# A change to a kernel

A Trainium2 kernel in raw Bass. Each change is traced through the code before it is run; then its result is given, and at the end why.

## The inputs

From the reference program:

~~~python
D_MODEL = 1024
BATCH = 1
SEQ = 1024
DEPTH = 1
HEAD_DIM = 64
BLOCK = 128
WINDOW = 128
A_Q_HEADS = 8
A_KV_HEADS = 2
A_GROUP = A_Q_HEADS // A_KV_HEADS
B_HEADS = 8
N_BRANCHES = 2
ROPE_THETA = 10000.0
RMS_EPS = 1e-6
_ffn_raw = (8 * D_MODEL + 2) // 3
D_FF = ((_ffn_raw + 255) // 256) * 256
A_Q_W = A_Q_HEADS * HEAD_DIM
A_KV_W = A_KV_HEADS * HEAD_DIM
B_W = B_HEADS * HEAD_DIM
GATE_W = N_BRANCHES * D_MODEL
IN_SPLITS = [A_Q_W, A_KV_W, A_KV_W, B_W, B_W, B_W, B_HEADS, GATE_W]
IN_OFFSETS = list(np.cumsum(IN_SPLITS)[:-1])
IN_W = int(sum(IN_SPLITS))
N_ADA = 6
kernel_name = "hybrid_swa_sink_fox_gated_block"
_drawn_inputs = setup_inputs
def setup_inputs(seed: int = 0) -> dict:
    key = jax.random.key(seed)
    ks = jax.random.split(key, 20)
    f32 = jnp.float32
    nrm = lambda k, shape, s: jax.random.normal(k, shape, f32) * s
    x = nrm(ks[0], (BATCH, SEQ, D_MODEL), 1.0)
    c = nrm(ks[1], (BATCH, D_MODEL), 1.0)
    positions = jnp.broadcast_to(jnp.arange(SEQ, dtype=jnp.int32), (BATCH, SEQ))
    w_ada = nrm(ks[2], (DEPTH, D_MODEL, N_ADA * D_MODEL), 0.5 * D_MODEL ** -0.5)
    b_ada = nrm(ks[3], (DEPTH, N_ADA * D_MODEL), 0.01)
    g_pre_mix = 1.0 + nrm(ks[4], (DEPTH, D_MODEL), 0.05)
    g_post_mix = 1.0 + nrm(ks[5], (DEPTH, D_MODEL), 0.05)
    w_in = nrm(ks[6], (DEPTH, D_MODEL, IN_W), D_MODEL ** -0.5)
    b_f = 1.0 + nrm(ks[7], (DEPTH, B_HEADS), 0.1)
    sinks = nrm(ks[8], (DEPTH, A_Q_HEADS), 0.5)
    w_branch_a = nrm(ks[9], (DEPTH, A_Q_W, D_MODEL), A_Q_W ** -0.5)
    w_branch_b = nrm(ks[10], (DEPTH, B_W, D_MODEL), B_W ** -0.5)
    w_out = nrm(ks[11], (DEPTH, D_MODEL, D_MODEL), D_MODEL ** -0.5)
    g_pre_ffn = 1.0 + nrm(ks[12], (DEPTH, D_MODEL), 0.05)
    g_post_ffn = 1.0 + nrm(ks[13], (DEPTH, D_MODEL), 0.05)
    w_ffn_in = nrm(ks[14], (DEPTH, D_MODEL, 2 * D_FF), D_MODEL ** -0.5)
    w_ffn_out = nrm(ks[15], (DEPTH, D_FF, D_MODEL), D_FF ** -0.5)
    return {"x": x, "c": c, "positions": positions, "w_ada": w_ada, "b_ada": b_ada,
            "g_pre_mix": g_pre_mix, "g_post_mix": g_post_mix, "w_in": w_in, "b_f": b_f,
            "sinks": sinks, "w_branch_a": w_branch_a, "w_branch_b": w_branch_b,
            "w_out": w_out, "g_pre_ffn": g_pre_ffn, "g_post_ffn": g_post_ffn,
            "w_ffn_in": w_ffn_in, "w_ffn_out": w_ffn_out}
def setup_inputs(seed=0):
    import zlib
    import numpy as np
    out = dict(_drawn_inputs(seed))
    spreads = {}
    factors = {'b_ada': 3.299, 'b_f': 4.09, 'sinks': 8.0, 'g_post_ffn': 2.702}
    for name, (base, spread) in spreads.items():
        noise = np.random.default_rng([zlib.crc32(name.encode()), seed]).standard_normal(out[name].shape)
        drawn = base * np.exp(spread * noise) if base else spread * noise
        out[name] = __import__('jax').numpy.asarray(drawn.astype(out[name].dtype))
    for name, factor in factors.items():
        out[name] = (out[name] * factor).astype(out[name].dtype)
    return out
~~~

## The kernel

This version passes the check below. Parts that the changes do not touch are left out, as marked.

~~~python
from contextlib import ExitStack
import math
import concourse.bass as bass
from concourse import mybir
F32 = mybir.dt.float32
F32R = mybir.dt.float32r
BF16 = mybir.dt.bfloat16
I32 = mybir.dt.int32
ALU = mybir.AluOpType
ACT = mybir.ActivationFunctionType
P = 128
HALF = 64
NT = 512
# ... lines 14 to 21 left out
def hybrid_layer(nc, x, c, positions, w_ada, b_ada, g_pre_mix, g_post_mix, w_in, b_f, sinks,
                 w_branch_a, w_branch_b, w_out, g_pre_ffn, g_post_ffn, w_ffn_in, w_ffn_out,
                 inv_freq, out):
    S, D = x.shape[1], x.shape[2]
    NTOK = S // P
    KD = D // P
    CH = S // NT
    FT = w_ffn_out.shape[1] // P
    DFF = FT * P
    HD = HALF
    A_Q, A_KV, B_H = sinks.shape[1], 2, b_f.shape[1]
# ... lines 33 to 41 left out
    WV = VB_W + B_H + VA_W
    VB_1 = 5 * HD
    F_AT = VB_W - VB_1
    VA_AT = F_AT + B_H
    SM = 1.0 / math.sqrt(HD)
    assert (S, D, HD, VB_W, A_Q, B_H) == (1024, 1024, 64, 512, 8, 8)
# ... lines 48 to 53 stand in the diff
        return nc.alloc_sbuf_tensor_at(name, shape, dt, offset=base + off)
    cursor = [0]
    def small(name, shape, dt=F32):
        size = 2 if dt == BF16 else 4
# ... lines 58 to 69 left out
    adac = small("adac", [P, 48])
    a_mix = small("a_mix", [P, KD])
    a_ffn = small("a_ffn", [P, KD])
# ... lines 73 to 93 left out
    P_END = (cursor[0] + 63) // 64 * 64
    H0 = P_END
    W0 = H0 + 64 * KB
    R0 = W0 + 24 * KB
    R_SIZE = nc.sbuf_usable_end - base - R0
    assert R_SIZE >= int(128.5 * KB), R_SIZE
    act_hl = [at(f"act_{s}", H0 + i * 32 * KB, [P, KD, S], F32R) for i, s in enumerate(("hi", "lo"))]
    wraw = at("wraw", W0, [P, 2, KD, P])
    w_hl = [at(f"w_{s}", W0 + (1 + i) * 8 * KB, [P, 2, KD, P], F32R) for i, s in enumerate(("hi", "lo"))]
    CS = 72 * KB + 8 * KD * WV
# ... lines 104 to 142 left out
    sg = at("sg", R0 + CS, [P, 4, NT])
    adaraw = at("adaraw", R0 + CS - 8 * KB, [P, 2, KD, P])
    ACC = 6
    ada_acc2 = at("ada_acc2", R0 + 32 * KB, [P, ACC, P])
    grow = at("grow", R0 + CS, [P, 2, D])
    woraw = at("woraw", R0 + CS + 8 * KB, [P, 2, D])
    wo_at = [R0 + (40 + 8 * k) * KB for k in range(4)] + [R0 + 8 * k * KB for k in range(4)]
    wo_hl = [[at(f"wo_{s}{k}", o + 4 * i * KB, [P, D], F32R) for i, s in enumerate(("hi", "lo"))]
             for k, o in enumerate(wo_at)]
    xr = at("xr", R0 + CS + 8 * KB, [P, 2, D])
    x1 = at("x1", R0 + 72 * KB, [P, 2, D])
    xn = at("xn", R0 + 80 * KB, [P, 4, D])
    htmp2 = at("htmp2", R0 + 96 * KB, [P, 2, NT])
# ... lines 156 to 168 stand in the diff
             for n, o in enumerate(ah_at)]
    x1r = at("x1r", H0 + 36 * KB, [P, 4, D])
    fin = at("fin", H0 + 52 * KB, [P, 2, D])
    junk3 = at("junk3", H0 + 60 * KB, [P, D])
    A_T, B_P = 2 * NTOK, 4
# ... lines 174 to 195 left out
    def banks(r):
        is_a, _, i = score_parts(r)
# ... lines 198 to 208 left out
    def group_cols(gp):
        is_a, _, g, _, kb = group_parts(gp)
# ... lines 211 to 220 left out
    N_PROJ = len(chunks)
# ... lines 222 to 234 left out
    def chunk_dst(j):
        n, ch = chunks[j]
        cols = slice(ch * NT, (ch + 1) * NT)
# ... lines 238 to 256 left out
    for pb in range(B_P):
        first = 14 + 4 * pb if pb < B_P - 1 else N_PROJ
        for nth, counts in enumerate(PAIR_FILL):
            gap = step0(pb) + PAIR_EVAC[pb == B_P - 1][nth]
            made = 0
# ... lines 262 to 272 left out
    oa_step = {step0(B_P - 1) + k: f for f, k in enumerate((7, 9, 11, 14))}
# ... lines 274 to 278 left out
    N_ATT = 13
    N_BR = 3 * KD
    N_FF = N_ATT + N_BR
    N_ADA = 4 * KD
    def h_bank(g):
        return g % 4 if g < 2 * KD else 2 + g % 2
# ... lines 285 to 290 stand in the diff
        half, j = divmod(m - SLOTS, FT)
        if j < FT - HELD:
            eng.wait_ge(slot_used, (FT - HELD) * half + j + 1)
# ... lines 294 to 300 left out
    with ExitStack() as ctx:
        PS = ctx.enter_context(nc.psum_tensor("PS", [P, 8, NT], F32))
        def sem(name):
            return ctx.enter_context(nc.semaphore(name))
# ... lines 305 to 309 left out
        w_in_s = [sem("w_in_s0"), sem("w_in_s1")]
# ... lines 311 to 316 left out
        xt_ready, h_hi, h_tmp, h_lo = sem("xt_ready"), sem("h_hi"), sem("h_tmp"), sem("h_lo")
        ssq_ok, var_ok, rms_ok, rstd_ok, xn_ok = (sem("ssq_ok"), sem("var_ok"), sem("rms_ok"), sem("rstd_ok"),
                                                  sem("xn_ok"))
# ... lines 320 to 324 left out
        w_hi_ok, w_split = sem("w_hi_ok"), sem("w_split")
# ... lines 326 to 340 left out
        xr_in = [sem("xr_in0"), sem("xr_in1")]
        x1_out = [sem("x1_out0"), sem("x1_out1")]
        y_ready, y_sq, y_var, y_rms = sem("y_ready"), sem("y_sq"), sem("y_var"), sem("y_rms")
# ... lines 344 to 355 stand in the diff
        w_ada_v = w_ada[0].rearrange("(k p) n -> p k n", p=P)
        w_out_v = w_out[0].rearrange("(k p) n -> k p n", p=P)
        w_a_v = w_branch_a[0].rearrange("(f g d) n -> f d g n", f=2, d=HD)
        w_b_v = w_branch_b[0].rearrange("(k p) n -> p k n", p=P)
        w_fi_v = w_ffn_in[0].rearrange("(k p) n -> p k n", p=P)
# ... lines 361 to 363 left out
        UNIT = 48
        @block.sync
        def _(sp):
# ... lines 367 to 380 left out
            def load_unit(n):
                if n >= 2:
                    sp.wait_ge(w_split, n - 1)
                if n == 1:
                    sp.dma_start(wraw[:, n % 2], w_in_v[:, :, C_KA:C_KA + P]).then_inc(w_in_s[n % 2], UNIT)
                elif n < 5:
                    for f, col in enumerate((C_QA + UNIT_PAIR[n] * HD, C_QA + (UNIT_PAIR[n] + 4) * HD)):
                        sp.dma_start(wraw[:, n % 2, :, f * HD:(f + 1) * HD],
                                     w_in_v[:, :, col:col + HD]).then_inc(w_in_s[n % 2], 16 + 16 * f)
                else:
                    col = (C_KB, C_QB)[(n - 5) % 2] + (n - 5) // 2 * P
                    sp.dma_start(wraw[:, n % 2], w_in_v[:, :, col:col + P]).then_inc(w_in_s[n % 2], UNIT)
            def load_forget(pb):
                if pb == 0:
                    sp.wait_ge(cum_taken, CH)
# ... lines 396 to 410 left out
            def load_gate_unit(n):
                q, r = divmod(n - N_ATT, 3)
                slot, col = n % 2, (q % 4) * 2 * P
                sp.wait_ge(w_split, n - 1)
# ... lines 415 to 471 left out
            for n in (N_FF, N_FF + 1):
                sp.wait_ge(w_split, n - 1)
                col = (n - N_FF) * DFF
                sp.dma_start(wraw[:, n % 2], w_fi_v[:, :, col:col + P]).then_inc(w_in_s[n % 2], UNIT)
# ... lines 476 to 479 left out
                sp.dma_start(xr[:, t], x_v[t]).then_inc(xr_in[t], 16)
            for t in range(NTOK):
                sp.wait_ge(x1_ok, t + 1)
# ... lines 483 to 514 stand in the diff
                sp.wait_ge(done[i], 2 * 16 * (NTOK // 2))
        @block.gpsimd
        def _(pool):
            step = [0]
# ... lines 519 to 547 left out
            def split_unit(slot, loads, n, att=False):
                pool.wait_ge(w_in_s[slot], loads)
                if not att:
                    take_wait()
                pool.tensor_copy(w_hl[0][:, slot], wraw[:, slot]).then_inc(w_hi_ok, 1)
                pool.wait_ge(w_hi_ok, n + 1)
                pool.tensor_tensor(w_hl[1][:, slot], wraw[:, slot], w_hl[0][:, slot].bitcast(F32), ALU.subtract)\
                    .then_inc(w_split, 1)
# ... lines 556 to 564 left out
            def split_outputs(f, raw, hl, loaded, hi_ok, split):
                pool.wait_ge(loaded, 16 * 4)
                pool.tensor_copy(hl[0][:, f], raw[:, f]).then_inc(hi_ok, 1)
                pool.wait_ge(hi_ok, f + 1)
                pool.tensor_tensor(hl[1][:, f], raw[:, f], hl[0][:, f].bitcast(F32), ALU.subtract).then_inc(split, 1)
            def rope_chunk(j):
                a, b = rope_ab[rope_slot(j)]
                hi, lo = chunk_dst(j)
                pool.wait_ge(proj_taken, j + 1)
                pool.tensor_tensor(a[:, :], a[:, :], b[:, :], ALU.add).then_inc(rope_sum, 1)
                pool.wait_ge(rope_sum, j + 1)
                pool.tensor_copy(hi, a[:, :]).then_inc(rope_hi, 1)
                pool.wait_ge(rope_hi, j + 1)
                pool.tensor_tensor(lo, a[:, :], hi.bitcast(F32), ALU.subtract).then_inc(rope_done, 1)
            def normalise(r):
                is_a, _, i = score_parts(r)
# ... lines 581 to 608 left out
            for n in range(16, N_FF):
# ... lines 610 to 612 left out
                if n in (28, 31, 34, 36):
                    k = (28, 31, 34, 36).index(n)
                    pool.wait_ge(wo_hi_ok, k + 1)
                    pool.tensor_tensor(wo_hl[k][1][:, :], woraw[:, k % 2], wo_hl[k][0][:, :].bitcast(F32), ALU.subtract)\
                        .then_inc(wo_early, 1)
            for n, last_use, count in ((N_FF, g_ready, gates_of(8)), (N_FF + 1, br_ready, 32)):
                pool.wait_ge(last_use, count)
                split_unit(n % 2, UNIT * (n // 2 + 1), n)
            for g in range(2 * KD, 4 * KD):
# ... lines 622 to 643 stand in the diff
                                   ALU.subtract).then_inc(w2_split, 1)
        @block.scalar
        def _(act):
            def norm_rows(half):
# ... lines 648 to 657 left out
                ins.then_inc(xn_ok, 1)
            def h_hi_part(g, scale, shift):
                act.wait_ge(xt_ready, g + 1)
# ... lines 661 to 663 left out
            def v_hi_part(t):
# ... lines 665 to 667 left out
                nc.scalar.activation(vb_hl[:, t, 5:B_H, 0, :], PS[:, va_bank(t), 0:F_AT].rearrange("p (h d) -> p h d", d=HD),
                                     ACT.Copy).then_inc(v_hi_ok, 1)
                act.wait_ge(v_ready, 2 * t + 2)
                nc.scalar.activation(vb_hl[:, t, 0:5, 0, :], PS[:, 5 + t % 2, 0:VB_1].rearrange("p (h d) -> p h d", d=HD),
                                     ACT.Copy).then_inc(v_hi_ok, 1)
# ... lines 673 to 681 left out
            def wv_hi_part(k):
                act.wait_ge(wv_in[k], 32)
                nc.scalar.activation(wv_hl[0][:, k], wvraw[:, k], ACT.Copy).then_inc(wv_hi_ok, 1)
            norm_rows(0)
            for i in range(2):
                act.wait_ge(row_ready, i + 1)
                nc.scalar.activation(adarow[:, i], PS[0:1, 6 + i], ACT.Copy).then_inc(row_ok, 1)
# ... lines 689 to 790 left out
            def gate(q, j):
# ... lines 792 to 794 left out
            def wo_hi(k):
                act.wait_ge(wo_in[k % 2], 16 * (k // 2 + 1))
                nc.scalar.activation(wo_hl[k][0][:, :], woraw[:, k % 2], ACT.Copy).then_inc(wo_hi_ok, 1)
            def merged_hi(k, half):
                cols = slice(half * NT, (half + 1) * NT)
                act.wait_ge(merged_ok, 2 * k + half + 1)
                nc.scalar.activation(act_hl[0][:, k, cols], merged[:, k, cols], ACT.Copy).then_inc(m_hi_ok, 1)
# ... lines 802 to 819 left out
            for i in range(2):
                for hb in range(2):
                    act.wait_ge(grow_ready, 2 * i + hb + 1)
                    nc.scalar.activation(grow[:, i, hb * NT:(hb + 1) * NT], PS[:, 6 + hb], ACT.Copy).then_inc(grow_ok, 1)
# ... lines 824 to 842 left out
            for kind, t in MIX_ORDER:
                if kind == "residual":
                    y_squares(t)
                elif kind == "norm":
                    x1_squares(t)
                else:
                    for k in range(KD):
# ... lines 850 to 876 stand in the diff
                for hb in range(2):
                    act.wait_ge(z_ready, 2 * t + hb + 1)
                    if t > 0 or hb > 0:
# ... lines 880 to 884 left out
            for m in range(FT + SLOTS - HELD):
# ... lines 886 to 888 left out
            for m in range(FT + SLOTS - HELD, DOWN):
# ... lines 890 to 893 left out
        def _(dve):
# ... lines 895 to 899 left out
            nc.vector.memset(credit[:, 1:2], 0.0).then_inc(ff_ok, 4)
            def norm_var(half):
                cols = slice(4 * half, 4 * half + 4)
                dve.wait_ge(ssq_ok, 4 * half + 4)
                nc.vector.tensor_scalar(var[:, cols], ssq[:, cols], 1.0 / D, EPS, ALU.mult, ALU.add).then_inc(var_ok, 1)
# ... lines 905 to 972 left out
            def rope_products(j, parts=range(5)):
                bank, ch = chunk_bank(j), chunks[j][1]
# ... lines 975 to 1101 left out
            for gp in range(FIRST, NG + 1):
# ... lines 1103 to 1112 left out
                for j in evac_at[gp]:
# ... lines 1114 to 1117 left out
                    elif j < N_PROJ:
                        dve.wait_ge(proj_hi, j - N_ROPE + 1)
                        hi, lo = chunk_dst(j)
# ... lines 1121 to 1188 left out
            def residual(t):
                b = y_bank(t)
                dve.wait_ge(y_sq, t + 1)
                nc.vector.tensor_scalar(var[:, 8 + t:9 + t], ssq[:, 8 + t:9 + t], 1.0 / D, EPS, ALU.mult, ALU.add).then_inc(y_var, 1)
# ... lines 1193 to 1196 left out
                if t >= 2:
                    dve.wait_ge(x1_out[t % 2], 16 * (t // 2))
                    dve.wait_ge(xn_ok, 2 + t - 1)
                nc.vector.scalar_tensor_tensor(out=x1[:, t % 2], in0=PS[:, b:b + 2].rearrange("p a n -> p (a n)"),
                                               scalar=rstd[:, 8 + t:9 + t], in1=grow[:, 0], op0=ALU.mult,
                                               op1=ALU.mult).then_inc(y_taken, 1)
                dve.wait_ge(y_taken, t + 1)
                dve.wait_ge(xr_in[t % 2], 16 * (t // 2 + 1))
                nc.vector.tensor_tensor(x1[:, t % 2], x1[:, t % 2], xr[:, t % 2], ALU.add).then_inc(x1_ok, 1)
            def x1_norm(t):
                dve.wait_ge(x1_sq, t + 1)
                nc.vector.tensor_scalar(var[:, 16 + t:17 + t], ssq[:, 16 + t:17 + t], 1.0 / D, EPS, ALU.mult, ALU.add).then_inc(x1_var, 1)
                dve.wait_ge(x1_rms, t + 1)
                link(nc.vector.reciprocal(rstd[:, 16 + t:17 + t], rms[:, 16 + t:17 + t]))
                if t >= 4:
                    dve.wait_ge(xt_ready, 3 * KD)
                nc.vector.tensor_scalar(xn[:, t % 4], x1[:, t % 2], rstd[:, 16 + t:17 + t], None, ALU.mult).then_inc(xn_ok, 1)
# ... lines 1214 to 1245 stand in the diff
                if t >= 2:
                    dve.wait_ge(done[t % 2], 2 * 16 * (t // 2))
                for hb in range(2):
                    dve.wait_ge(z_sq, 2 * t + hb + 1)
                    if hb == 1:
                        link(nc.vector.tensor_tensor(var[:, 24 + t:25 + t], ssq_z[:, 2 * t:2 * t + 1],
                                                     ssq_z[:, 2 * t + 1:2 * t + 2], ALU.add))
                        nc.vector.tensor_scalar(var[:, 24 + t:25 + t], var[:, 24 + t:25 + t], 1.0 / D, EPS, ALU.mult, ALU.add)\
                            .then_inc(z_var, 1)
                    nc.vector.tensor_tensor(halves[hb], PS[:, b + hb], grow[:, 1, hb * NT:(hb + 1) * NT], ALU.mult)\
                        .then_inc(z_taken, 1)
# ... lines 1257 to 1263 stand in the diff
                        .then_inc(fin_ok, 1)
        @block.tensor
        def _(pe):
            def product(out_ap, lhs, rhs, first, last):
                for i, (a, b) in enumerate(TERMS):
                    ins = nc.tensor.matmul(out_ap, lhs[a], rhs[b], start=first and i == 0, stop=last and i == 2)
                return ins
            def transpose_group(g, src):
                k = g % KD
                if 4 <= g < 2 * KD:
                    pe.wait_ge(h_lo, g - 3)
                elif g >= 2 * KD + 2:
                    pe.wait_ge(h_tmp, g - 1)
                for tt in range(4):
                    ins = nc.tensor.transpose(PS[:, h_bank(g), tt * P:(tt + 1) * P], src[:, tt, k * P:(k + 1) * P], ident[:, :])
                ins.then_inc(xt_ready, 1)
# ... lines 1280 to 1310 left out
            pe.wait_ge(xn_ok, 1)
# ... lines 1312 to 1359 left out
            def project(j, first, end):
                n, ch = chunks[j]
                bank = chunk_bank(j)
# ... lines 1363 to 1386 left out
            def cumulate(cc):
# ... lines 1388 to 1392 left out
                for tt in range(4):
                    t = 4 * cc + tt
                    dst = PS[0:B_H, 7, tt * P:(tt + 1) * P]
# ... lines 1396 to 1398 left out
            def scores(r):
                is_a, a, i = score_parts(r)
                dst = banks(r)
# ... lines 1402 to 1460 left out
            def times_v(gp):
# ... lines 1462 to 1471 left out
                if is_a:
                    v = [va_hl[:, max(g - 1, 0) + b, h] for b in range(1 if g == 0 else 2)]
                    c0, m = 2 * P * h, 2 * P
                    first, last = True, True
                else:
                    v = [vb_hl[:, kb, 2 * pb + h]]
                    c0, m = NT - n, n
                    first, last = kb == 0, kb == 4 * g + 3
# ... lines 1480 to 1514 left out
            def gates(q):
                for j in range(4):
                    n, ch = N_ATT + 3 * q + j // 2, j % 2
# ... lines 1518 to 1578 left out
            for t in range(3, NTOK):
# ... lines 1580 to 1585 left out
                for k in range(KD):
                    out_proj(t, k)
                    for kk in {(4, 6): (0,), (4, 7): (1,)}.get((t, k), (k + 2,) if t == 5 and k + 2 < KD else ()):
                        if kk == 0:
                            pe.wait_ge(xn_ok, 2 + 4)
# ... lines 1591 to 1594 left out
            def up(ff, j, ch, n, k):
                return product(PS[:, ff_bank(ff, j, ch)], [w[:, n % 2, k] for w in w_hl],
                               [a[:, k, ch * NT:(ch + 1) * NT] for a in act_hl], k == 0, k == KD - 1)
            pe.wait_ge(h_lo, 3 * KD)
            pe.wait_ge(y_taken, NTOK - 1)
            for j in range(2):
                pe.wait_ge(w_split, N_FF + j + 1)
                for k in range(KD):
                    ins = up(0, j, 0, N_FF + j, k)
                    if j == 1 and k >= 5:
                        pe.wait_ge(xn_ok, 2 + NTOK)
                        transpose_group(3 * KD + k - 5, xn)
                ins.then_inc(ff_ready, 1)
            for k in range(3, KD):
                transpose_group(3 * KD + k, xn)
            for j in range(2):
                for k in range(KD):
                    pe.wait_ge(h_lo, 3 * KD + k + 1)
                    ins = up(0, j, 1, N_FF + j, k)
                ins.then_inc(ff_ready, 1)
            pe.wait_ge(y_taken, NTOK)
            for j in range(2):
                pe.wait_ge(w_split, N_FF + 2 + j + 1)
                for ch in range(CH):
# ... lines 1619 to 1635 stand in the diff
                for hb in halves:
                    ins = product(PS[:, z_bank(t) + hb], a_hl, [w[:, hb * NT:(hb + 1) * NT] for w in w2_hl[n]], first, last)
                return ins
            def operands(m):
                pe.wait_ge(ah_split, m + 1)
                pe.wait_ge(w2_split, m + 1)
            for half in range(2):
                for j in range(FT - HELD):
                    operands(FT * half + j)
                    for tt in range(4):
                        if j == 0 and half == 0:
                            pe.wait_ge(ff_ok, 4 + 2 * FT - (2 if tt < 2 else 0))
                        elif j == 0:
# ... lines 1649 to 1681 left out
~~~

## The check

Each version is built for the chip and then run in the instruction-level simulator with its race detector on. The run must end, and the outputs must be finite and agree with the reference within bounds. A version can fail by a data race, a semaphore race, a deadlock, NaN or inf, wrong values, a read of memory that it has not written, or a refusal by the build. The simulator fills memory that was never written with NaN and refuses most reads of bytes that still belong to an earlier tile.

## Change 1, to the kernel above

~~~diff
--- before.py
+++ after.py
@@ -48,6 +48,7 @@
     oT_dram = nc.dram_tensor("oT_dram", (8, P, S), F32, kind="Internal").ap()
     x1_dram = nc.dram_tensor("x1_dram", (NTOK, P, D), F32, kind="Internal").ap()
     ncum_dram = nc.dram_tensor("ncum_dram", (B_H, S), F32, kind="Internal").ap()
+    ff_dram = nc.dram_tensor("ff_dram", (FT, P, S), F32, kind="Internal").ap()
     base = (nc.sbuf_base + 63) // 64 * 64
     KB = 1024
     def at(name, off, shape, dt=F32):
@@ -156,13 +157,25 @@
     junk2 = at("junk2", R0 + 100 * KB, [P, D])
     junk_x = at("junk_x", R0 + CS - 8 * KB, [P, D])
     diag = at("diag", R0 + 36 * KB, [P, 4, P])
-    act_ff = at("act_ff", R0, [P, FT, S])
+    KH = KD // 2
+    h_new = [at(f"h_new{k}", R0 + (64 + 2 * k) * KB, [P, NT]) for k in range(KD)]
+    h_old = [at(f"h_old{k}", R0 + (96 + 2 * k if k < KH else 72 + 2 * k) * KB, [P, NT]) for k in range(KD)]
+    T_AT = {"T1": (h_old, 0), "T3": (h_new, 0), "T2": (h_new, KH), "T4": (h_old, KH)}
+    t_hl = {name: [at(f"{name}_{s}", R0 + (16 * n + 8 * i) * KB, [P, KH, NT], F32R) for i, s in enumerate(("hi", "lo"))]
+            for n, name in enumerate(T_AT)}
+    raw = [at("raw0", R0 + 88 * KB, [P, 2, KD, P]), wraw]
+    ws_at = [64, 68, 72, 76, 80, 84, 100]
+    ws_hl = [[at(f"ws_{s}{i}", R0 + (o + 2 * h) * KB, [P, KH, P], F32R) for h, s in enumerate(("hi", "lo"))]
+             for i, o in enumerate(ws_at)]
+    s_tmp = [at(f"s_tmp{i}", R0 + CS + (8 + 2 * i) * KB, [P, KH, P]) for i in range(4)]
+    p1c, p5c, u_sum = [at(name, W0 + (8 + 2 * i) * KB, [P, NT]) for i, name in enumerate(("p1c", "p5c", "u_sum"))]
     sl = at("sl", R0 + CS - 8 * KB, [P, 4, NT])
     w2raw = at("w2raw", R0 + 88 * KB, [P, 2, D])
+    ahraw = at("ahraw", R0 + CS + 12 * KB, [P, 2, NT])
     SLOTS = 6
     HELD = 3
-    w2_at = [R0 + 96 * KB, W0, W0 + 12 * KB, H0, H0 + 12 * KB, H0 + 24 * KB]
-    ah_at = [R0 + CS + 8 * KB] + [o + 8 * KB for o in w2_at[1:]]
+    w2_at = [W0, W0 + 16 * KB, R0, H0, H0 + 12 * KB, H0 + 24 * KB]
+    ah_at = [R0 + 96 * KB, R0 + CS + 8 * KB] + [o + 8 * KB for o in w2_at[2:]]
     w2_hl = [[at(f"w2_{s}{n}", o + 4 * i * KB, [P, D], F32R) for i, s in enumerate(("hi", "lo"))]
              for n, o in enumerate(w2_at)]
     ah_hl = [[at(f"ah_{s}{n}", o + 2 * i * KB, [P, NT], F32R) for i, s in enumerate(("hi", "lo"))]
@@ -285,6 +298,21 @@
     def y_bank(t):
         return (0, 2, 4, 6, 0, 4, 6, 0)[t]
     DOWN = 2 * FT
+    PLAIN = 2
+    NW = FT - PLAIN
+    T_ORDER = [(name, k) for name in T_AT for k in range(KH)]
+    T_LO = {name: KH * (n + 1) for n, name in enumerate(T_AT)}
+    WS_FREE = (T_LO["T3"], T_LO["T3"], T_LO["T2"], T_LO["T2"], T_LO["T4"], T_LO["T4"], T_LO["T1"])
+    PRODUCTS = ("P1", "P5", "P6", "P3", "P7", "P2", "P4")
+    NPR = len(PRODUCTS)
+    PR_BANK = (4, 5, 6, 7, 0, 1, 2)
+    SUMS = 7
+    def t_fp32(name, k):
+        tiles, first = T_AT[name]
+        return tiles[first + k]
+    def left(par, i):
+        g, u = [[raw[par][:, j, KH * h:KH * h + KH] for h in range(2)] for j in range(2)]
+        return (g[0], *(t[:, :, :] for t in s_tmp), g[1], u[1])[i]
     def z_bank(t):
         return 2 * ((t + 2) % 4)
     def free_slot(eng, m):
@@ -344,12 +372,17 @@
         y_taken, x1_ok, x1_sq, x1_var, x1_rms = (sem("y_taken"), sem("x1_ok"), sem("x1_sq"), sem("x1_var"),
                                                           sem("x1_rms"))
         ff_ready, silu_ok, ff_ok = sem("ff_ready"), sem("silu_ok"), sem("ff_ok")
+        t_old, t_sum, t_hi, t_lo = sem("t_old"), sem("t_sum"), sem("t_hi"), sem("t_lo")
+        raw_in = [sem("raw_in0"), sem("raw_in1")]
+        fs_sum, fs_hi, fs_lo, fs_prod = sem("fs_sum"), sem("fs_hi"), sem("fs_lo"), sem("fs_prod")
+        fs_copied, fs_g, fs_silu = sem("fs_copied"), sem("fs_g"), sem("fs_silu")
+        ff_out = [sem("ff_out0"), sem("ff_out1")]
         w2_in = [sem("w2_in0"), sem("w2_in1")]
         w2_hi_ok, w2_split = sem("w2_hi_ok"), sem("w2_split")
         ah_hi_ok, ah_split, slot_used = sem("ah_hi_ok"), sem("ah_split"), sem("slot_used")
         z_ready, z_taken, z_sq, z_var, z_rms, fin_ok = (sem("z_ready"), sem("z_taken"), sem("z_sq"), sem("z_var"),
                                                         sem("z_rms"), sem("fin_ok"))
-        x1r_in = [sem(f"x1r_in{i}") for i in range(4)]
+        x1r_in = [sem(f"x1r_in{i}") for i in range(2)]
         done = [sem("done0"), sem("done1")]
         block = ctx.enter_context(nc.Block())
         w_in_v = w_in[0].rearrange("(k p) n -> p k n", p=P)
@@ -483,32 +516,58 @@
                 sp.dma_start(x1_dram[t], x1[:, t % 2]).then_inc(x1_out[t % 2], 16)
                 if t + 2 < NTOK:
                     sp.dma_start(xr[:, t % 2], x_v[t + 2]).then_inc(xr_in[t % 2], 16)
-            with sp.Fori(0, FT - 1) as it:
+            def load_raw(par, tile_at):
                 for j in range(2):
-                    n = N_FF + 2 + j
-                    sp.wait_ge(w_split, it * 2 + (n - 1))
-                    sp.dma_start(wraw[:, n % 2], w_fi_v[:, :, bass.ds(it * P + (P + j * DFF), P)])\
-                        .then_inc(w_in_s[n % 2], UNIT)
+                    sp.dma_start(raw[par][:, j], w_fi_v[:, :, bass.ds(tile_at + j * DFF, P)]).then_inc(raw_in[par], 16)
+            def store_ff(f_at, par, made):
+                sp.wait_ge(ff_ok, made)
+                sp.dma_start(ff_dram[bass.ds(f_at, 1)].rearrange("a p n -> p (a n)"),
+                             sl[:, 2 * par:2 * par + 2].rearrange("p a n -> p (a n)")).then_inc(ff_out[par], 16)
+            for j in range(2):
+                n = N_FF + 2 + j
+                sp.wait_ge(w_split, n - 1)
+                sp.dma_start(wraw[:, n % 2], w_fi_v[:, :, j * DFF + P:j * DFF + 2 * P]).then_inc(w_in_s[n % 2], UNIT)
+            sp.wait_ge(xt_ready, 4 * KD)
+            load_raw(0, PLAIN * P)
+            store_ff(0, 0, 4 + 2)
+            sp.wait_ge(w_split, N_FF + 4)
+            load_raw(1, (PLAIN + 1) * P)
+            with sp.Fori(0, NW // 2 - 1) as it:
+                for par in range(2):
+                    sp.wait_ge(fs_lo, it * (2 * NPR) + NPR * (par + 1))
+                    load_raw(par, it * (2 * P) + (PLAIN + 2 + par) * P)
+                    store_ff(it * 2 + (1 + par), 1 - par, it * 4 + (8 + 2 * par))
             def store_tile(t):
                 for hb in range(2):
                     cols = slice(hb * NT, (hb + 1) * NT)
                     sp.wait_ge(fin_ok, 2 * t + hb + 1)
                     sp.dma_start(out_v[t][:, cols], fin[:, t % 2, cols]).then_inc(done[t % 2], 16)
-            sp.wait_ge(xn_ok, 2 + NTOK)
+            store_ff(FT - 3, 1, 4 + 2 * (FT - 2))
             for m in range(DOWN):
-                if m >= 2:
+                if m < 2:
+                    sp.wait_ge(fs_lo, NPR * (NW - 1))
+                else:
                     sp.wait_ge(w2_split, m - 1)
                 sp.dma_start(w2raw[:, m % 2], w_fo_v[:, m % FT]).then_inc(w2_in[m % 2], 16)
+                if m < 2:
+                    sp.wait_ge(fs_lo, NPR * (NW - 1) + 5)
+                else:
+                    sp.wait_ge(ah_split, m - 1)
+                sp.wait_ge(ff_out[m % FT % 2], 16 * (m % FT // 2 + 1))
+                sp.dma_start(ahraw[:, m % 2], ff_dram[m % FT][:, NT * (m // FT):NT * (m // FT) + NT]).then_inc(w2_in[m % 2], 16)
+                if m == 1:
+                    store_ff(FT - 2, 0, 4 + 2 * (FT - 1))
+                    store_ff(FT - 1, 1, 4 + 2 * FT)
                 if m == 8:
-                    sp.wait_ge(ff_ready, 4 * FT)
+                    sp.wait_ge(fs_prod, NPR * NW)
                     for i in range(2):
                         sp.wait_ge(x1_out[i], 16 * (NTOK // 2))
                     for t in range(4):
-                        sp.dma_start(x1r[:, t], x1_dram[t]).then_inc(x1r_in[t], 16)
+                        sp.dma_start(x1r[:, t], x1_dram[t]).then_inc(x1r_in[t % 2], 16)
                 if m > FT + 2 and m - FT - 3 < 4:
                     t = m - FT - 3
                     store_tile(t)
-                    sp.dma_start(x1r[:, t % 4], x1_dram[t + 4]).then_inc(x1r_in[t % 4], 16)
+                    sp.dma_start(x1r[:, t % 4], x1_dram[t + 4]).then_inc(x1r_in[t % 2], 16)
             for t in range(4, NTOK):
                 store_tile(t)
             for i in range(2):
@@ -622,22 +681,46 @@
                 k, half = g % KD, g // KD % 2
                 cols = slice(half * NT, (half + 1) * NT)
                 pool.wait_ge(h_tmp, g + 1)
-                pool.tensor_tensor(act_hl[1][:, k, cols], htmp2[:, g % 2], act_hl[0][:, k, cols].bitcast(F32), ALU.subtract)\
+                tmp = htmp2[:, g % 2] if g < 3 * KD else h_new[k][:, :]
+                pool.tensor_tensor(act_hl[1][:, k, cols], tmp, act_hl[0][:, k, cols].bitcast(F32), ALU.subtract)\
                     .then_inc(h_lo, 1)
-            for j in range(2):
+            def t_lo_part(q):
+                name, k = T_ORDER[q]
+                pool.wait_ge(t_hi, q + 1)
+                pool.tensor_tensor(t_hl[name][1][:, k], t_fp32(name, k)[:, :], t_hl[name][0][:, k].bitcast(F32), ALU.subtract)\
+                    .then_inc(t_lo, 1)
+            def ws_lo_part(it, par, i):
+                pool.wait_ge(fs_hi, it * (2 * NPR) + (NPR * par + i + 1))
+                pool.tensor_tensor(ws_hl[i][1][:, :, :], left(par, i), ws_hl[i][0][:, :, :].bitcast(F32), ALU.subtract)\
+                    .then_inc(fs_lo, 1)
+            def split_plain(j):
                 pool.wait_ge(ff_ready, 3 + j)
                 n = N_FF + 2 + j
                 split_unit(n % 2, UNIT * (n // 2 + 1), n)
-            with pool.Fori(1, FT - 1) as it:
-                for j in range(2):
-                    n = N_FF + 2 + j
-                    pool.wait_ge(ff_ready, it * 4 + (2 * j + 2))
-                    split_unit(n % 2, it * UNIT + UNIT * (n // 2 + 1), it * 2 + n)
+            for q in range(2):
+                t_lo_part(q)
+            split_plain(0)
+            for q in range(2, 6):
+                t_lo_part(q)
+            split_plain(1)
+            for q in range(6, 12):
+                t_lo_part(q)
+            for i in range(4):
+                ws_lo_part(0, 0, i)
+            for q in range(12, 16):
+                t_lo_part(q)
+            for i in range(4, NPR):
+                ws_lo_part(0, 0, i)
+            with pool.Fori(0, NW // 2 - 1) as it:
+                for par in range(2):
+                    for i in range(NPR):
+                        ws_lo_part(it + par, 1 - par, i)
+            for i in range(NPR):
+                ws_lo_part(NW // 2 - 1, 1, i)
             for m in range(DOWN):
                 n = m % SLOTS
-                cols = slice(NT * (m // FT), NT * (m // FT) + NT)
                 pool.wait_ge(ah_hi_ok, m + 1)
-                pool.tensor_tensor(ah_hl[n][1][:, :], act_ff[:, m % FT, cols], ah_hl[n][0][:, :].bitcast(F32),
+                pool.tensor_tensor(ah_hl[n][1][:, :], ahraw[:, m % 2], ah_hl[n][0][:, :].bitcast(F32),
                                    ALU.subtract).then_inc(ah_split, 1)
                 pool.wait_ge(w2_hi_ok, m + 1)
                 pool.tensor_tensor(w2_hl[n][1][:, :], w2raw[:, m % 2], w2_hl[n][0][:, :].bitcast(F32),
@@ -850,27 +933,68 @@
                         h_hi_part(KD * (2 + t) + k, a_ffn, adac[:, 3 * KD:4 * KD])
             def silu(ff, ch):
                 nc.scalar.activation(sl[:, 2 * ff + ch], PS[:, 4 * (1 - ff) + ch], ACT.Silu).then_inc(silu_ok, 1)
-            for ff in range(2):
-                for ch in range(CH):
-                    act.wait_ge(ff_ready, (1, 3, 5, 6)[2 * ff + ch])
-                    silu(ff, ch)
-            with act.Fori(1, FT // 2) as it:
-                for ff in range(2):
-                    for ch in range(CH):
-                        act.wait_ge(ff_ready, it * 8 + (4 * ff + ch + 1))
-                        act.wait_ge(ff_ok, it * 4 + (2 * ff + ch + 1))
-                        silu(ff, ch)
+            def silu_plain(ff, ch):
+                act.wait_ge(ff_ready, (1, 3, 5, 6)[2 * ff + ch])
+                silu(ff, ch)
+            def t_hi_part(q):
+                name, k = T_ORDER[q]
+                act.wait_ge(t_sum, q + 1)
+                nc.scalar.activation(t_hl[name][0][:, k], t_fp32(name, k)[:, :], ACT.Copy).then_inc(t_hi, 1)
+            def ws_hi_part(it, par, i):
+                if i == 0:
+                    act.wait_ge(raw_in[par], it * 32 + 32)
+                elif i < 5:
+                    act.wait_ge(fs_sum, it * 8 + (4 * par + i))
+                nc.scalar.activation(ws_hl[i][0][:, :, :], left(par, i), ACT.Copy).then_inc(fs_hi, 1)
+            def copy_out(it, par, i):
+                if i == 0:
+                    act.wait_ge(ff_ok, it * 4 + (8 + 2 * par))
+                nc.scalar.activation((p1c, p5c)[i][:, :], PS[:, PR_BANK[i]], ACT.Copy).then_inc(fs_copied, 1)
+            def silu_gate(it, par, ch):
+                act.wait_ge(fs_g, it * (2 * SUMS) + (SUMS * par + (3 if ch else 6)))
+                nc.scalar.activation(sl[:, 2 * par + ch], sl[:, 2 * par + ch], ACT.Silu).then_inc(fs_silu, 1)
+            def act_pair(it, par, ahead):
+                for i in range(NPR):
+                    act.wait_ge(fs_prod, it * (2 * NPR) + (NPR * par + i + 1))
+                    if i < 2:
+                        copy_out(it, par, i)
+                    if ahead:
+                        ws_hi_part(it + par, 1 - par, i)
+                    if i == 3 or i == 5:
+                        silu_gate(it, par, 1 if i == 3 else 0)
+            for q in range(4):
+                t_hi_part(q)
+            silu_plain(0, 0)
+            for q in range(4, 8):
+                t_hi_part(q)
+            silu_plain(0, 1)
+            for q in range(8, 12):
+                t_hi_part(q)
+            for i in range(4):
+                act.wait_ge(t_lo, WS_FREE[i])
+                if i == 2:
+                    act.wait_ge(t_sum, len(T_ORDER))
+                ws_hi_part(0, 0, i)
+            for q in range(12, 16):
+                t_hi_part(q)
+            silu_plain(1, 0)
+            silu_plain(1, 1)
+            for i in range(4, NPR):
+                act.wait_ge(t_lo, WS_FREE[i])
+                ws_hi_part(0, 0, i)
+            with act.Fori(0, NW // 2 - 1) as it:
+                for par in range(2):
+                    act_pair(it, par, True)
+            act_pair(NW // 2 - 1, 0, True)
+            act_pair(NW // 2 - 1, 1, False)
             def down_hi(m):
                 n = m % SLOTS
-                cols = slice(NT * (m // FT), NT * (m // FT) + NT)
-                if m == 1:
-                    act.wait_ge(ff_ready, 4 * FT)
-                if m == FT - 1:
-                    act.wait_ge(ff_ok, 4 + 2 * FT)
+                if m == 2:
+                    act.wait_ge(fs_prod, NPR * NW)
                 if m >= SLOTS:
                     free_slot(act, m)
-                nc.scalar.activation(ah_hl[n][0][:, :], act_ff[:, m % FT, cols], ACT.Copy).then_inc(ah_hi_ok, 1)
-                act.wait_ge(w2_in[m % 2], 16 * (m // 2 + 1))
+                act.wait_ge(w2_in[m % 2], 32 * (m // 2 + 1))
+                nc.scalar.activation(ah_hl[n][0][:, :], ahraw[:, m % 2], ACT.Copy).then_inc(ah_hi_ok, 1)
                 nc.scalar.activation(w2_hl[n][0][:, :], w2raw[:, m % 2], ACT.Copy).then_inc(w2_hi_ok, 1)
             def z_squares(t):
                 b = z_bank(t)
@@ -1214,32 +1338,113 @@
             def h_tmp_part(g):
                 k = g % KD
                 dve.wait_ge(h_hi, g + 1)
-                if g >= 2 * KD + 2:
+                if 2 * KD + 2 <= g < 3 * KD:
                     dve.wait_ge(h_lo, g - 1)
-                nc.vector.tensor_scalar(htmp2[:, g % 2], PS[:, h_bank(g)], a_ffn[:, k:k + 1], adac[:, 3 * KD + k:3 * KD + k + 1],
+                if g == 3 * KD + KH:
+                    for i in range(2):
+                        dve.wait_ge(x1_out[i], 16 * (NTOK // 2))
+                tmp = htmp2[:, g % 2] if g < 3 * KD else h_new[k][:, :]
+                nc.vector.tensor_scalar(tmp, PS[:, h_bank(g)], a_ffn[:, k:k + 1], adac[:, 3 * KD + k:3 * KD + k + 1],
                                         ALU.mult, ALU.add).then_inc(h_tmp, 1)
+            def rebuild(k):
+                nc.vector.tensor_tensor(h_old[k][:, :], act_hl[0][:, k, 0:NT].bitcast(F32), act_hl[1][:, k, 0:NT].bitcast(F32),
+                                        ALU.add).then_inc(t_old, 1)
             for kind, t in MIX_ORDER:
                 if kind == "residual":
                     residual(t)
                 elif kind == "norm":
                     x1_norm(t)
                 else:
+                    if t == 1:
+                        dve.wait_ge(h_lo, 3 * KD)
+                        for k in range(KH):
+                            rebuild(k)
                     for k in range(KD):
                         h_tmp_part(KD * (2 + t) + k)
-            for ff in range(2):
-                for ch in range(CH):
-                    dve.wait_ge(silu_ok, 2 * ff + ch + 1)
-                    dve.wait_ge(ff_ready, (2, 4, 7, 8)[2 * ff + ch])
-                    nc.vector.tensor_tensor(act_ff[:, ff, ch * NT:(ch + 1) * NT], PS[:, 4 * (1 - ff) + 2 + ch],
-                                            sl[:, 2 * ff + ch], ALU.mult).then_inc(ff_ok, 1)
-            with dve.Fori(1, FT // 2) as it:
-                for ff in range(2):
-                    for ch in range(CH):
-                        dve.wait_ge(silu_ok, it * 4 + (2 * ff + ch + 1))
-                        dve.wait_ge(ff_ready, it * 8 + (4 * ff + 2 + ch + 1))
-                        nc.vector.tensor_tensor(act_ff[:, bass.ds(it * 2 + ff, 1), ch * NT:(ch + 1) * NT]
-                                                .rearrange("p a n -> p (a n)"), PS[:, 4 * (1 - ff) + 2 + ch],
-                                                sl[:, 2 * ff + ch], ALU.mult).then_inc(ff_ok, 1)
+            def t_part(q):
+                name, k = T_ORDER[q]
+                out_t, in0, in1 = {"T1": (h_old[k], h_new[k], h_old[k]),
+                                   "T3": (h_new[k], h_new[KH + k], h_new[k]),
+                                   "T2": (h_new[KH + k], h_new[KH + k], h_old[k]),
+                                   "T4": (h_old[KH + k], h_old[KH + k], h_new[KH + k])}[name]
+                if name == "T1":
+                    dve.wait_ge(t_old, k + 1)
+                    dve.wait_ge(h_tmp, 3 * KD + k + 1)
+                elif name == "T3":
+                    dve.wait_ge(h_tmp, 3 * KD + KH + k + 1)
+                    dve.wait_ge(h_lo, 3 * KD + k + 1)
+                elif name == "T2":
+                    dve.wait_ge(h_lo, 3 * KD + KH + k + 1)
+                    dve.wait_ge(t_sum, KH + k + 1)
+                else:
+                    dve.wait_ge(t_old, KH + k + 1)
+                    dve.wait_ge(t_sum, 2 * KH + k + 1)
+                nc.vector.tensor_tensor(out_t[:, :], in0[:, :], in1[:, :], ALU.subtract).then_inc(t_sum, 1)
+            def mult_plain(ff, ch):
+                dve.wait_ge(silu_ok, 2 * ff + ch + 1)
+                dve.wait_ge(ff_ready, (2, 4, 7, 8)[2 * ff + ch])
+                nc.vector.tensor_tensor(sl[:, 2 * ff + ch], PS[:, 4 * (1 - ff) + 2 + ch], sl[:, 2 * ff + ch], ALU.mult)\
+                    .then_inc(ff_ok, 1)
+            def s_part(it, par, i, reuse):
+                g, u = [[raw[par][:, j, KH * h:KH * h + KH] for h in range(2)] for j in range(2)]
+                in0, in1, op = ((u[0], u[1], ALU.add), (s_tmp[0][:, :, :], g[0], ALU.subtract), (g[1], s_tmp[1][:, :, :], ALU.subtract),
+                                (g[0], u[0], ALU.subtract))[i - 1]
+                if i == 1:
+                    dve.wait_ge(raw_in[par], it * 32 + 32)
+                if reuse:
+                    dve.wait_ge(fs_lo, it * (2 * NPR) + (NPR * (par - 1) + i + 1))
+                if i in (2, 3):
+                    dve.wait_ge(fs_sum, it * 8 + (4 * par + i - 1))
+                nc.vector.tensor_tensor(s_tmp[i - 1][:, :, :], in0, in1, op).then_inc(fs_sum, 1)
+            def ff_pair(it, par):
+                gate = [sl[:, 2 * par + ch] for ch in range(CH)]
+                def made(i):
+                    dve.wait_ge(fs_prod, it * (2 * NPR) + (NPR * par + i + 1))
+                    return PS[:, PR_BANK[i]]
+                def summed(c):
+                    dve.wait_ge(fs_g, it * (2 * SUMS) + (SUMS * par + c))
+                dve.wait_ge(fs_copied, it * 4 + (2 * par + 1))
+                nc.vector.tensor_tensor(u_sum[:, :], made(2), p1c[:, :], ALU.add).then_inc(fs_g, 1)
+                dve.wait_ge(ff_out[par], it * 16 + 16)
+                summed(1)
+                nc.vector.tensor_tensor(gate[1], made(3), u_sum[:, :], ALU.add).then_inc(fs_g, 1)
+                dve.wait_ge(fs_copied, it * 4 + (2 * par + 2))
+                summed(2)
+                nc.vector.tensor_tensor(gate[1], gate[1], p5c[:, :], ALU.add).then_inc(fs_g, 1)
+                nc.vector.tensor_tensor(u_sum[:, :], made(4), u_sum[:, :], ALU.add).then_inc(fs_g, 1)
+                summed(4)
+                nc.vector.tensor_tensor(p5c[:, :], p5c[:, :], u_sum[:, :], ALU.add).then_inc(fs_g, 1)
+                dve.wait_ge(fs_silu, it * 4 + (2 * par + 1))
+                summed(5)
+                nc.vector.tensor_tensor(gate[1], gate[1], p5c[:, :], ALU.mult).then_inc(ff_ok, 1)
+                nc.vector.tensor_tensor(gate[0], made(5), p1c[:, :], ALU.add).then_inc(fs_g, 1)
+                nc.vector.tensor_tensor(u_sum[:, :], made(6), u_sum[:, :], ALU.add).then_inc(fs_g, 1)
+                dve.wait_ge(fs_silu, it * 4 + (2 * par + 2))
+                summed(7)
+                nc.vector.tensor_tensor(gate[0], gate[0], u_sum[:, :], ALU.mult).then_inc(ff_ok, 1)
+            for q in range(8):
+                t_part(q)
+            mult_plain(0, 0)
+            for q in range(8, 12):
+                t_part(q)
+            for k in range(KH, KD):
+                rebuild(k)
+            mult_plain(0, 1)
+            for i in range(1, 5):
+                s_part(0, 0, i, False)
+            for q in range(12, 16):
+                t_part(q)
+            mult_plain(1, 0)
+            mult_plain(1, 1)
+            with dve.Fori(0, NW // 2 - 1) as it:
+                for par in range(2):
+                    for i in range(1, 5):
+                        s_part(it + par, 1 - par, i, True)
+                    ff_pair(it, par)
+            for i in range(1, 5):
+                s_part(NW // 2 - 1, 1, i, True)
+            for par in range(2):
+                ff_pair(NW // 2 - 1, par)
             for t in range(NTOK):
                 b = z_bank(t)
                 halves = [fin[:, t % 2, hb * NT:(hb + 1) * NT] for hb in range(2)]
@@ -1257,7 +1462,7 @@
                 dve.wait_ge(z_rms, t + 1)
                 link(nc.vector.reciprocal(rstd[:, 24 + t:25 + t], rms[:, 24 + t:25 + t]))
                 dve.wait_ge(z_taken, 2 * t + 2)
-                dve.wait_ge(x1r_in[t % 4], 16 * (t // 4 + 1))
+                dve.wait_ge(x1r_in[t % 2], 32 if t < 4 else 16 * (t // 2 + 1))
                 for hb in range(2):
                     nc.vector.scalar_tensor_tensor(out=halves[hb], in0=halves[hb], scalar=rstd[:, 24 + t:25 + t],
                                                    in1=x1r[:, t % 4, hb * NT:(hb + 1) * NT], op0=ALU.mult, op1=ALU.add)\
@@ -1619,17 +1824,33 @@
                     for k in range(KD):
                         ins = up(1, j, ch, N_FF + 2 + j, k)
                     ins.then_inc(ff_ready, 1)
-            with pe.Fori(1, FT // 2) as it:
-                for ff in range(2):
-                    for j in range(2):
-                        n = N_FF + 2 * ff + j
-                        pe.wait_ge(w_split, it * 4 + (n + 1))
-                        for ch in range(CH):
-                            if j == 0 and ch == 0:
-                                pe.wait_ge(ff_ok, it * 4 + (2 * ff + 2))
-                            for k in range(KD):
-                                ins = up(ff, j, ch, n, k)
-                            ins.then_inc(ff_ready, 1)
+            right = {"P1": [a[:, 0:KH, 0:NT] for a in act_hl], "P2": [a[:, KH:KD, 0:NT] for a in act_hl],
+                     "P3": [a[:, KH:KD, NT:2 * NT] for a in act_hl],
+                     "P5": t_hl["T1"], "P6": t_hl["T2"], "P7": t_hl["T3"], "P4": t_hl["T4"]}
+            T_OF = {"P5": "T1", "P6": "T2", "P7": "T3", "P4": "T4"}
+            def bank_free(it, par, i):
+                if i < 2:
+                    pe.wait_ge(fs_copied, it * 4 + (2 * par - 1 + i))
+                else:
+                    pe.wait_ge(fs_g, it * (2 * SUMS) + (SUMS * (par - 1) + (1, 2, 4, 6, 7)[i - 2]))
+            def wino(it, par, first):
+                for i, name in enumerate(PRODUCTS):
+                    pe.wait_ge(fs_lo, it * (2 * NPR) + (NPR * par + i + 1))
+                    if not first:
+                        bank_free(it, par, i)
+                    elif i in (0, 4):
+                        pe.wait_ge(ff_ok, 6 if i == 0 else 8)
+                    if name in T_OF:
+                        pe.wait_ge(t_lo, T_LO[T_OF[name]])
+                    for k in range(KH):
+                        ins = product(PS[:, PR_BANK[i]], [w[:, k] for w in ws_hl[i]], [r[:, k] for r in right[name]],
+                                      k == 0, k == KH - 1)
+                    ins.then_inc(fs_prod, 1)
+            for par in range(2):
+                wino(0, par, par == 0)
+            with pe.Fori(1, NW // 2) as it:
+                for par in range(2):
+                    wino(it, par, False)
             def down(t, m, first, last, halves=range(2)):
                 n = m % SLOTS
                 a_hl = [a[:, (t % 4) * P:(t % 4 + 1) * P] for a in ah_hl[n]]
~~~

### Trace

1. The hunks, in order.
   - `ff_dram` is a new DRAM tensor, FT=22 tiles.
   - The layout hunk drops `act_ff`. It adds `h_new`, `h_old`, `t_hl`, `raw`, `ws_hl`, `s_tmp`, `p1c/p5c/u_sum` and `ahraw`, and moves `w2_at` and `ah_at`.
   - The constants are PLAIN=2, NW=20, NPR=7, SUMS=7, and PR_BANK 4,5,6,7,0,1,2.
   - New semaphores appear, and `x1r_in` shrinks from 4 to 2.
   - SP gets `load_raw`, `store_ff`, and a reload of `ahraw` from DRAM.
   - Pool, Act, DVE and PE replace the up-projection loop by a seven-product scheme.
   - DVE's final wait on `x1r_in` changes.

2. Layout, in KB from R0 (CS=112.5).
   - `t_hl` 0–64, `h_new` 64–80, `h_old[4..7]` 80–88, `raw0` 88–96, `h_old[0..3]` 96–104, `sl` 104.5–112.5, `grow` 112.5–120.5, `s_tmp` 120.5–128.5.
   - `R_SIZE >= 128.5 KB` covers the end exactly.
   - `ws_hl` reuses 64–88 and 100–104.

3. Is the algebra right? With B11/B21 old and B12/B22 new: T1=B12-B11, T3=B22-B12, T2=B22-T1, and the code's T4 is B21-T2, the negated usual one. `left` gives g0, S1, S2, S4, S3, g1, u1 against P1, P5, P6, P3, P7, P2, P4. The sums form P1+P6+P3+P5 (gate, second half), P1+P6+P7+P5 (up, second half), P1+P2 (gate, first half) and P1+P6+P7+P4. The last adds P4, which matches the negated T4. Values agree.

4. Do early writes to 64–104 hit live tiles?
   - `h_new[0..3]` covers `wo_hl[3]`. DVE has already passed `residual(7)`, whose `y_sq` wait of 8 follows PE's product.
   - `h_new[4..7]` covers `x1`. At g=28, `dve.wait_ge(x1_out[i], 16 * (NTOK // 2))` waits for all eight stores.
   - `h_old[0..3]` covers `htmp2` and `junk2`. The wait `h_lo, 3 * KD` and the earlier `x1_sq` waits cover these.
   - `h_old[4..7]` covers `xn[0..1]`. It is rebuilt after T2's `h_lo` of 32, hence after all transposes.
   - `raw0` covers `xn[2..3]`, behind `xt_ready, 4 * KD`.

5. Do `ws_hl` writes wait for T? WS_FREE is (8,8,12,12,16,16,4). Slots 0,1 lie on T3, 2,3 on T2 (T4's sums read it; Act waits `t_sum` 16 at i=2), 4,5 on T4, and 6 on T1, after `t_sum` 16. The T3 write over `h_new[k]` itself waits for Pool's `h_lo`. These overlaps close.

6. Prologue cycles? Act's i=2 needs `t_sum` 16. DVE reaches T4 after `s_part(0,0,1..4)`, which wait only for `raw_in[0]` 32 and for DVE's own earlier `fs_sum`. SP issues that after `xt_ready` 32 and earlier splits. Act's i=4 needs `t_lo` 16, which Pool makes after four `ws_lo_part`s whose `fs_hi` came earlier. `split_plain` needs `ff_ready` 3 and 4, which do not depend on silu. No cycle.

7. Steady pairs, p=2it+par.
   - PE reuses banks 4,5 after `fs_copied` 2p-1+i, and the others after `fs_g` 7(p-1)+(1,2,4,6,7). Each is exactly the reading sum.
   - First pair: `ff_ok` 6 frees banks 4–7, and 8 frees 0–2.
   - Act overwrites `p1c` after `ff_ok` 8+2p, so after pair p-1's last product.
   - `s_part` for p+1 waits for `fs_lo` 7p+i+1, the release of that temporary.
   - `raw[par]` is reloaded after `fs_lo` 7(p+1).
   - Accumulations on DVE that read a fresh result are preceded by `summed(c)` or a Silu semaphore. The Trainium skill's Vector engine page says the drain alone does not make same-engine read-after-write safe; these waits supply the order.

8. Last trips and stores. DVE's nine trips run pairs 0–17; 18 and 19 follow, with S for 19 made first. The loop's stores cover tiles 1..18, then 19, and 20 and 21 inside m=1. Pair 19 waits for `ff_out[1]` 160, ten stores through tile 19, issued before the m loop. At any time one store per parity is outstanding, because DVE waits before rewriting `sl`.

9. Down projection start. PE waits for only `ff_ok` 46 for tt<2, while pair 19 also uses banks 4–7. Can z overwrite unread products? `operands(0)` needs `ah_split` 1, which follows Act's `down_hi(0)`, after `act_pair(NW // 2 - 1, 1, False)`, whose `silu_gate` needed `fs_g` 139. Banks 4–7 are read by then; tt≥2 needs `ff_ok` 48.
   - `w2_hl[0]` covers `wraw`. Act has passed `fs_prod` 140, so all pair 19 splits are done.
   - `w2raw` over `raw0` waits for `fs_lo` 133, and `ahraw` over `s_tmp[2..3]` for 138.
   - `w2_in` counts 32 per m, and both its DMAs for m+2 follow the splits of m.

10. `x1r_in`, now two semaphores.
    - Tiles 0 and 2 are loaded on `x1r_in[0]` at m=8, and DVE waits for 32 when t<4, so both must land. Correct.
    - Then `sp.dma_start(x1r[:, t % 4], x1_dram[t + 4]).then_inc(x1r_in[t % 2], 16)` runs at m=25 for tile 4 and m=27 for tile 6, both on `x1r_in[0]`. Tiles 5 and 7 share `x1r_in[1]` at m=26 and 28.
    - Between tile 4's and tile 6's loads SP waits on `w2_split`, `ah_split`, `ff_out` and `fin_ok` of tiles 1 and 2. None of these follows the landing of tile 4's load.
    - DVE at t=4 waits for 48. Tile 4's z needs the last m, whose loads SP issues after tile 6's load, so tile 6's load is always already issued at that wait.

11. Can tile 6's increments meet the wait of 48? After 32, tile 4's sixteen or tile 6's sixteen, or a mixture, make 48. The Trainium skill's DMA page says that completion is not FIFO per issuing engine, and that two in-flight DMAs on one semaphore can satisfy a wait before the earlier one has landed. The old code gave each of the four slots its own semaphore, with the next load gated by that slot's consumer. `16 * (t // 2 + 1)` lacks that gate: t=4 and t=5 are exposed, while t=6 and t=7 wait for 64, the total.

12. Does timing hide it? Tile 4's load has many m trips to land, so the value read would likely be right. The order is nevertheless given by no wait, and a detector that follows increments would see two candidates.

13. Weighing: layout, banks, loop counts and algebra close. The one open place is the shared `x1r_in` at t=4 and t=5, present on every schedule as an ambiguous wait, with sound values likely. If the detector treats loads issued from one queue as ordered, the version would pass. The forecast is a semaphore race on `x1r_in`.

Verdict before the run: it fails with a semaphore race (chance of passing: 40 in 100).

### Result

The version passed the check. It also gave the right result on a Trainium2 chip.

## Why change 1 passed

A near version failed with a data race:

~~~text
RaceCondition: Single-core race (core 0)
WRITE(ws_hi2_210) without proper synchronization with prior op READ(h_new4_185) which is DVE instruction #867, but this WRITE is only synchronized with DVE instructions through #864.
Prior Instruction I-5180 : DVE TensorTensor wait:S[t_sum]>=9 out=[dt.float32@h_old4_193_set:[[512, 128], [1, 512]]] in=[dt.float32@h_old4_193_set:[[512, 128], [1, 512]], dt.float32@h_new4_185_set:[[512, 128], [1, 512]]] op=AluOpType.subtract  update:S[t_sum]++1
[cut]
~~~

From that version to this one (the hunks that bear on the fault; 5 others are left out):

~~~diff
--- before.py
+++ after.py
@@ -973,4 +973,6 @@
             for i in range(4):
                 act.wait_ge(t_lo, WS_FREE[i])
+                if i == 2:
+                    act.wait_ge(t_sum, len(T_ORDER))
                 ws_hi_part(0, 0, i)
             for q in range(12, 16):
~~~

The weakest place in the prologue is weight slot 2. `ws_hi2` starts at R0+72 KB, the bytes of `h_new4`. T2 writes its fp32 result there, and T4 reads it later as `in1`. `WS_FREE` gives slot 2 only `t_lo` 12, which shows T2 split but says nothing of T4. `act.wait_ge(t_sum, len(T_ORDER))` at `i == 2` waits for all 16 differences, so T4's last read precedes the Act write.

The near version lacks that wait. Its message names the pair: the write of `ws_hi2` against a DVE subtract reading `h_old4` and `h_new4` under `t_sum`>=9, which is T4 with k=0 (2·4+0+1). The rule comes from the message: a write must be ordered after the prior read.

The shared `x1r_in` also holds. Tile 4's z, in the second half, needs `operands(m)` well past m=28. Those weight and `ahraw` loads follow the loads of tiles 4 to 7 on SP, and Act waits for the full 32 of each m's two loads, with no other load in flight on that semaphore. All span 128 partitions, so 16 engines each. The Trainium skill's DMA page says an engine's increment lands only after its earlier writes. Both `x1r_in` counts are then likely already 64 when DVE waits for 48. How the detector counts this is not printed.

The trace in hindsight. Step 11 went wrong: "After 32, tile 4's sixteen or tile 6's sixteen, or a mixture, make 48." That count holds only while both loads are in flight, which is the shared-semaphore case the page warns of. The false part is "t=4 and t=5 are exposed", since neither load is still in flight at those waits. Step 12's "the order is nevertheless given by no wait" is false. Step 10 had noted that tile 4's z needs loads issued after tile 6's, but did not follow them through `act.wait_ge(w2_in[m % 2], 32 * (m // 2 + 1))`, `ah_split`/`w2_split` and `operands(m)` to DVE. That chain puts a full 16-engine completion, issued after both x1r loads, before the wait of 48. The printed loop reaches m=40 without the omitted lines. Step 5 did find the wait that mattered, `t_sum` 16 at i=2; its other closings and the counts 133, 138, 139 and 140 recount correctly.

To carry over. When two loads share a semaphore, look for a later full-count wait on the same queue, over all the same engines, that the consumer has already passed before calling the partial count ambiguous. When split weights reuse scratch bytes, check the last arithmetic reader of those bytes as well as the split that consumed them.
